# A change to a kernel

A Trainium2 kernel in raw Bass. Each change is traced through the code before it is run; then its result is given, and at the end why.

## The inputs

From the reference program:

~~~python
D_MODEL = 2048
BATCH = 1
SEQ = 256
DEPTH = 2
HEAD_DIM = 128
FOX_HEADS = 8
DSA_HEADS = 8
IDX_HEADS = 16
IDX_DIM = 64
IDX_TOPK_MAX = 256
SWA_HEADS = 32
SWA_KV_HEADS = 4
SWA_HEAD_DIM = 64
SWA_WINDOW = 128
Q_BLOCK = 128
DSA_Q_BLOCK = 64
ROPE_THETA = 10000.0
EPS = 1e-6
NEG = -1e30
FOX_W = FOX_HEADS * HEAD_DIM
DSA_W = DSA_HEADS * HEAD_DIM
SWA_W = SWA_HEADS * SWA_HEAD_DIM
SWA_KV_W = SWA_KV_HEADS * SWA_HEAD_DIM
EVEN_SPLITS = [FOX_W, FOX_W, FOX_W, FOX_W, FOX_HEADS,
               DSA_W, DSA_W, DSA_W, DSA_W,
               IDX_HEADS * IDX_DIM, IDX_DIM, IDX_HEADS]
EVEN_IN = sum(EVEN_SPLITS)
ODD_SPLITS = [SWA_W, SWA_KV_W, SWA_KV_W, SWA_W]
ODD_IN = sum(ODD_SPLITS)
N_EVEN = (DEPTH + 1) // 2
N_ODD = DEPTH // 2
kernel_name = "hybrid_fox_dsa_swa_gated"
_drawn_inputs = setup_inputs
def setup_inputs(seed: int = 0) -> dict:
    key = jax.random.key(seed)
    ks = jax.random.split(key, 13)
    nrm = lambda k, shape, s: jax.random.normal(k, shape, jnp.float32) * s
    gain = lambda k, shape: 1.0 + 0.02 * jax.random.normal(k, shape, jnp.float32)
    return {
        "x": nrm(ks[0], (BATCH, SEQ, D_MODEL), 1.0),
        "norm_even": gain(ks[1], (N_EVEN, D_MODEL)),
        "w_in_even": nrm(ks[2], (N_EVEN, D_MODEL, EVEN_IN), D_MODEL ** -0.5),
        "b_f_even": nrm(ks[3], (N_EVEN, FOX_HEADS), 0.1),
        "g_qk_fox": gain(ks[4], (N_EVEN, 2, HEAD_DIM)),
        "g_qk_dsa": gain(ks[5], (N_EVEN, 2, HEAD_DIM)),
        "g_kidx": gain(ks[6], (N_EVEN, IDX_DIM)),
        "w_out_even": nrm(ks[7], (N_EVEN, FOX_W + DSA_W, D_MODEL), (FOX_W + DSA_W) ** -0.5),
        "norm_odd": gain(ks[8], (N_ODD, D_MODEL)),
        "w_in_odd": nrm(ks[9], (N_ODD, D_MODEL, ODD_IN), D_MODEL ** -0.5),
        "g_qk_swa": gain(ks[10], (N_ODD, 2, SWA_HEAD_DIM)),
        "sinks": nrm(ks[11], (N_ODD, SWA_HEADS), 0.5),
        "w_out_odd": nrm(ks[12], (N_ODD, SWA_W, D_MODEL), SWA_W ** -0.5),
    }
def setup_inputs(seed=0):
    import zlib
    import numpy as np
    out = dict(_drawn_inputs(seed))
    spreads = {}
    factors = {'norm_even': 3.835,
     'b_f_even': 4.288,
     'g_qk_fox': 8.0,
     'g_qk_dsa': 8.0,
     'g_kidx': 6.165,
     'norm_odd': 8.0,
     'g_qk_swa': 8.0,
     'sinks': 33.726}
    for name, (base, spread) in spreads.items():
        noise = np.random.default_rng([zlib.crc32(name.encode()), seed]).standard_normal(out[name].shape)
        drawn = base * np.exp(spread * noise) if base else spread * noise
        out[name] = __import__('jax').numpy.asarray(drawn.astype(out[name].dtype))
    for name, factor in factors.items():
        out[name] = (out[name] * factor).astype(out[name].dtype)
    return out
~~~

## The kernel

This version passes the check below. Parts that the changes do not touch are left out, as marked.

~~~python
from contextlib import ExitStack
import concourse.bass as bass
from concourse import mybir
F32 = mybir.dt.float32
F32R = mybir.dt.float32r
ALU = mybir.AluOpType
ACT = mybir.ActivationFunctionType
AX = mybir.AxisListType
P = 128
T = 2
CW = 512
# ... lines 12 to 17 stand in the diff
SCORES_AT = [1, 4, 7, 10]
FLIP_AT = [3, 6, 9, 12]
PV_AT = [4, 7, 10, 13]
YFLIP_AT = [6, 9, 12, 15]
class Steps:
    def __init__(self, eng, sem):
        self.eng, self.sem, self.n, self.base = eng, sem, 0, 0
    def did(self, instruction):
        instruction.then_inc(self.sem, 1)
        self.n += 1
    def settle(self):
        self.eng.wait_ge(self.sem, self.base + self.n)
    def enter(self, turn, per_turn):
        self.base, self.start, self.per = turn * per_turn, self.n, per_turn
    def leave(self, turns):
        assert self.n - self.start == self.per, (self.sem, self.n - self.start)
        self.n, self.base = self.start + self.per * turns, 0
def hybrid_trunk(nc, x, norm_even, w_in_even, b_f_even, g_qk_fox, g_qk_dsa, g_kidx, w_out_even,
                 norm_odd, w_in_odd, g_qk_swa, sinks, w_out_odd, rope, out):
    D = x.shape[2]
    KT = D // P
    OC = D // CW
    V = KT // VK
# ... lines 41 to 43 left out
    SH, SKV, SD = 32, 4, 64
# ... lines 45 to 53 left out
    GROUP0 = 3
    OUT0 = GROUP0 + 16
    KV = OUT0 + OC
    SWA0 = KV + 1
    OUT1 = SWA0 + 8
    NCH = OUT1 + OC
    OUT_ORDER = ([(0, s) for s in range(6)] + [(1, s) for s in range(6)] + [(0, 6), (0, 7), (1, 6), (1, 7)]
                 + [(c, s) for c in (2, 3) for s in range(8)])
    ctx = ExitStack()
    with ctx:
        def sb(name, shape, dt=F32):
            return ctx.enter_context(nc.sbuf_tensor(name, shape, dt))
        def sem(name):
            return ctx.enter_context(nc.semaphore(name))
# ... lines 68 to 73 left out
        bias = sb("bias", [P, 12, 3 * P])
# ... lines 75 to 78 left out
        sq = sb("sq", [P, T, CW])
        tmp = sb("tmp", [P, T, CW])
        vals = sb("vals", [P, T, CW])
        gate = sb("gate", [P, T, CW])
        qT, kT = sb("qT", [P, 4, T * P]), sb("kT", [P, 4, T * P])
# ... lines 84 to 88 left out
        norms = sb("norms", [P, 2 * KT])
        small = sb("small", [P, 360])
        col = iter(range(0, 360))
        def cols(n):
            a = [next(col) for _ in range(n)][0]
            return small[:, a:a + n]
        one_c = cols(1)
        ssq = cols(8).rearrange("p (t c) -> p t c", t=T)
        ssum = cols(T)
        var, lnv, r0, na, nb, rinv = (cols(16) for _ in range(6))
        rstd, nrstd = cols(T), cols(T)
        negmax = cols(8).rearrange("p (b a t) -> p b a t", b=2, a=2)
# ... lines 101 to 106 stand in the diff
        bf_b = cols(H0)
        zf, nzf, azf, mzf, ezf, lzf, logf = (cols(T * H0).rearrange("p (t h) -> p t h", t=T) for _ in range(7))
        cq = cols(T * H0).rearrange("p (t h) -> p t h", t=T)
        top8 = cols(8)
        ssumq = cols(16)
        spare = cols(1)
        tri = ysb[:, :, :, :].rearrange("p b t n -> p (b t n)")[:, 0:2 * P]
        norm_rows = qT[0:2 * KT, 0, 0:P]
        rope_sb = kT[:, :, :].rearrange("p h n -> p (h n)")[:, 0:T * (HD + SD)].rearrange("p (t n) -> p t n", t=T)
# ... lines 116 to 122 left out
        lf_b = [vals[:, :, :].rearrange("p t (h n) -> p t h n", h=4), gate[:, :, :].rearrange("p t (h n) -> p t h n", h=4)]
        ps_proj = [ctx.enter_context(nc.psum_tensor(f"ps_proj{i}", [P, CW], F32)) for i in range(4)]
        ps_s = ctx.enter_context(nc.psum_tensor("ps_s", [P, CW], F32))
        ps_t = ctx.enter_context(nc.psum_tensor("ps_t", [P, CW], F32))
# ... lines 127 to 133 stand in the diff
        hi_ready, lo_ready, visit_done = sem("hi_ready"), sem("lo_ready"), sem("visit_done")
        chunk_read = sem("chunk_read")
        out_added = sem("out_added")
        consts_ready = sem("consts_ready")
        tables_ready = sem("tables_ready")
        norms_flipped, norms_ready = sem("norms_flipped"), sem("norms_ready")
        x_flipped, xhi_ready, xlo_ready = sem("x_flipped"), sem("xhi_ready"), sem("xlo_ready")
        squares_ready = sem("squares_ready")
        var_ready, root_ready = sem("var_ready"), sem("root_ready")
        rstd_ready = sem("rstd_ready")
        qk_read, qk_normed, qk_swapped, qk_ready = sem("qk_read"), sem("qk_normed"), sem("qk_swapped"), sem("qk_ready")
        qk_flipped, qkT_ready = sem("qk_flipped"), sem("qkT_ready")
        vals_ready, sig_ready, gate_ready = sem("vals_ready"), sem("sig_ready"), sem("gate_ready")
        scores_done, max_ready, prob_ready = sem("scores_done"), sem("max_ready"), sem("prob_ready")
        prob_flipped, probT_ready = sem("prob_flipped"), sem("probT_ready")
        pv_done, y_ready, y_flipped, yhi_ready, ylo_ready = (
            sem("pv_done"), sem("y_ready"), sem("y_flipped"), sem("yhi_ready"), sem("ylo_ready"))
        kv_picked, sinks_picked = sem("kv_picked"), sem("sinks_picked")
        ix_swapped, ix_roped, ix_flipped, ixT_ready = sem("ix_swapped"), sem("ix_roped"), sem("ix_flipped"), sem("ixT_ready")
        ik_swapped, ik_read = sem("ik_swapped"), sem("ik_read")
        logits_done, relu_ready, weighed = sem("logits_done"), sem("relu_ready"), sem("weighed")
        gate_abs, gate_soft, logf_ready, lfb_ready = sem("gate_abs"), sem("gate_soft"), sem("logf_ready"), sem("lfb_ready")
        cq_done, cq_ready, ck_done, ck_read = sem("cq_done"), sem("cq_ready"), sem("ck_done"), sem("ck_read")
        dve_did, act_did, pool_did = sem("dve_did"), sem("act_did"), sem("pool_did")
        w0 = w_in_even[0].rearrange("(k p) n -> p k n", p=P)
        w1 = w_in_odd[0].rearrange("(k p) n -> p k n", p=P)
        wo0 = w_out_even[0].rearrange("(k p) n -> p k n", p=P)
        wo1 = w_out_odd[0].rearrange("(k p) n -> p k n", p=P)
# ... lines 162 to 168 stand in the diff
            turns = 2 * c + s // RAW
            if isinstance(c, int) and c < GROUP0:
                return 16 * (turns + 1) + (16 * (turns - 3) if c == 2 else 0)
            return 16 * (turns + 1) + 32
        def event_of(kind, k=0):
            return {"rstd0": 0, "ik": 1, "even": 2 + k, "rstd1": 10, "kv": 11, "odd": 12 + k}[kind]
# ... lines 175 to 181 stand in the diff
                return sp.dma_start(w_raw[:, s % RAW, :, at:at + width],
                                    src[:, k:k + VK, bass.ds(first_col, width)]).then_inc(w_landed[s % RAW], 16)
            def ring_free(c, s):
                if not isinstance(c, int) or V * c + s >= RAW:
# ... lines 186 to 191 stand in the diff
                        weights(c, s, w0, AF, H0, at=IW)
            with sp.Fori(0, 2) as kind:
                with sp.Fori(0, 2) as half:
                    with sp.Fori(0, 4) as part:
                        for s in range(V):
                            c = kind * 8 + half * 4 + part + GROUP0
                            ring_free(c, s)
                            weights(c, s, w0, kind * DSA + half * CW + part * FW)
            sp.wait_ge(weighed, 9 + 9)
            for c in range(OC):
                sp.dma_start(resid[:, :, c * CW:(c + 1) * CW], x_dram[:, :, c * CW:(c + 1) * CW]).then_inc(resid_landed, 16)
            for v, (c, s) in enumerate(OUT_ORDER):
# ... lines 204 to 217 left out
            for c in range(OC):
                sp.wait_ge(out_added, OC + c + 1)
                sp.dma_start(out_dram[:, :, c * CW:(c + 1) * CW], resid[:, :, c * CW:(c + 1) * CW]).then_inc(out_stored, 16)
            sp.wait_ge(out_stored, 16 * OC)
        @block.tensor
        def _(pe):
            def project(c, s, bank, acts_hi, acts_lo, kt=None, width=CW, first=False, last=False):
                k0 = VK * s if kt is None else kt
                pe.wait_ge(lo_ready, V * c + s + 1)
                for k in range(VK):
                    for t in range(T):
                        o = ps_proj[2 * bank + t][:, 0:width]
                        a_hi = acts_hi[:, k0 + k, t * P:(t + 1) * P]
                        a_lo = acts_lo[:, k0 + k, t * P:(t + 1) * P]
                        h, l = w_hi[:, s % HL, k, 0:width], w_lo[:, s % HL, k, 0:width]
                        nc.tensor.matmul(o, a_hi, h, start=first and k == 0, stop=False)
# ... lines 234 to 249 stand in the diff
                if layer == 0:
                    pe.wait_ge(x_landed[c], 16)
                else:
                    pe.wait_ge(out_added, c + 1)
                if c >= 2:
                    pe.wait_ge(xlo_ready, OC * layer + c - 1)
                for k in range(4):
                    for t in range(T):
                        a = (k % 2) * 2 * P + t * P
                        mm = nc.tensor.transpose(banks[k // 2][:, a:a + P],
                                                 resid[:, t, c * CW + k * P:c * CW + (k + 1) * P], ident[:, :])
                mm.then_inc(x_flipped, 1)
# ... lines 262 to 286 left out
            def flip_prob(n, j, odd):
                pe.wait_ge(prob_ready, n + 1)
                for a in range(2 if odd else 1):
                    bank = (ps_p, ps_s)[a]
# ... lines 291 to 320 left out
            def attention(h, base, group, odd):
# ... lines 322 to 324 left out
                for j in range(4):
                    if h == PV_AT[j]:
                        (pv_odd if odd else pv_even)(base + j, j, group)
                for j in range(4):
                    if h == FLIP_AT[j]:
                        flip_prob(base + j, j, odd)
                for j in range(4):
                    if h == SCORES_AT[j]:
                        (scores_odd if odd else scores_even)(base + j, j, group)
            def output_stage(layer):
# ... lines 335 to 343 stand in the diff
                        pe.wait_ge(ylo_ready, base)
                    if v == 12:
# ... lines 346 to 348 left out
                    if layer == 0 and v == 20:
                        flip_x(1, 0)
                    if layer == 0 and v == 23:
                        flip_x(1, 1)
                    if layer == 0 and v == 29:
                        flip_x(1, 2)
                    project(c0 + v // V, v % V, (c0 + c) % 2, y_hi, y_lo, kt=VK * s, first=s == 0, last=s == 7)
# ... lines 356 to 375 stand in the diff
                        nc.tensor.matmul(ps_o[:, H0:2 * H0], tri[:, P:2 * P], logf[:, 0, :], start=True, stop=False)
                        nc.tensor.matmul(ps_o[:, H0:2 * H0], tri[:, 0:P], logf[:, 1, :], start=False, stop=True)\
                            .then_inc(cq_done, 1)
                    if 5 <= h < 9:
# ... lines 380 to 383 left out
                        bank = (ps_s, ps_t, ps_p, ps_o)[i]
                        for b in range(2):
                            for t in range(T):
                                a = b * 2 * P + t * P
                                mm = nc.tensor.transpose(bank[:, a:a + P], ix[:, t, (2 * i + b) * P:(2 * i + b + 1) * P],
# ... lines 389 to 409 left out
                    if 11 <= h < 19:
# ... lines 411 to 414 left out
                        for a, bank in enumerate((ps_s, ps_p)):
                            r = slice(a * ID, (a + 1) * ID)
                            nc.tensor.matmul(bank[:, 0:P], ixT[r, i, 0:P], ikT[r, 0:P], start=True, stop=True)
                            mm = nc.tensor.matmul(bank[:, P:3 * P], ixT[r, i, P:2 * P], ikT[r, :], start=True, stop=True)
# ... lines 419 to 424 left out
            pe.wait_ge(ck_read, 4)
            with pe.Fori(0, 3) as turn:
# ... lines 427 to 433 stand in the diff
                        if h in (22, 23):
                            flip_qk(turn * 4 + 6 + h - 22, h - 22)
            output_stage(0)
# ... lines 437 to 447 stand in the diff
                        flip_qk(18 + (h - 13) // 2, (h - 13) // 2)
            with pe.Fori(0, 3) as turn:
# ... lines 450 to 456 stand in the diff
            output_stage(1)
        @block.scalar
        def _(act):
            own = Steps(act, act_did)
            def split_hi(c, s, width=CW):
                act.wait_ge(w_landed[s % RAW], landed_count(c, s))
                if not isinstance(c, int) or V * c + s >= HL:
                    act.wait_ge(visit_done, V * c + s - HL + 1)
# ... lines 465 to 474 stand in the diff
                    act.wait_ge(x_landed[c], 16)
                else:
                    act.wait_ge(out_added, c + 1)
                if OC * layer + c:
                    act.wait_ge(squares_ready, OC * layer + c)
                for t in range(T):
                    i = nc.scalar.activation(tmp[:, t, :], resid[:, t, c * CW:(c + 1) * CW], ACT.Square,
                                             accum_out=ssq[:, t, c:c + 1])
                i.then_inc(squares_ready, 1)
                act.wait_ge(x_flipped, OC * layer + c + 1)
# ... lines 485 to 489 left out
            def root(e, n):
# ... lines 491 to 493 left out
                nc.scalar.activation(r0[:, 0:n], lnv[:, 0:n], ACT.Exp, scale=-0.5).then_inc(root_ready, 1)
            def read_index(c):
# ... lines 496 to 498 left out
                width = chunk_width(c)
# ... lines 500 to 502 left out
                i.then_inc(chunk_read, 1)
            def read_qk(c, bank, width, k, settled):
# ... lines 505 to 507 left out
                if settled is not None:
                    act.wait_ge(gate_ready, settled)
                for t in range(T):
                    ps = ps_proj[2 * bank + t][:, 0:width]
                    if width == CW:
                        q_to, s_to = qk[:, t, :], sq[:, t, :]
                    else:
                        q_to, s_to = (b[:, :, :].rearrange("p t n -> p (t n)")[:, t * width:(t + 1) * width] for b in (qk, sq))
                    nc.scalar.activation(q_to, ps, ACT.Copy, scale=rstd[:, t:t + 1])
                    i = nc.scalar.activation(s_to, ps, ACT.Square, scale=rstd[:, t:t + 1])
                i.then_inc(qk_read, 1)
            def copy_marker(to):
                own_i = nc.scalar.activation(lnv[:, 15:16], one_c, ACT.Copy)
                own_i.then_inc(to, 1)
            def read_vals(c, bank, at=0, width=CW):
                act.wait_ge(visit_done, (c + 1) * V)
                for t in range(T):
                    i = nc.scalar.activation(vals[:, t, 0:width], ps_proj[2 * bank + t][:, at:at + width],
                                             ACT.Copy, scale=rstd[:, t:t + 1])
                i.then_inc(vals_ready, 1)
# ... lines 528 to 537 stand in the diff
                nc.scalar.activation(sq[:, :, :], sq[:, :, :], ACT.Exp, scale=-1.0).then_inc(sig_ready, 1)
            def move_qkT(step, half, to):
                act.wait_ge(qk_flipped, step + 1)
                nc.scalar.activation(to[:, 2 * half:2 * half + 2, :].rearrange("p b n -> p (b n)"), ps_t[:, :], ACT.Copy)\
                    .then_inc(qkT_ready, 1)
            def exp_scores(n, j, odd):
                act.wait_ge(max_ready, n + 1)
# ... lines 545 to 555 stand in the diff
                for a in range(2 if odd else 1):
                    i = nc.scalar.activation(probT[:, a, :], (ps_p, ps_s)[a][:, 0:3 * P], ACT.Copy)
                i.then_inc(probT_ready, 1)
            def y_hi_part(n, kt):
                act.wait_ge(y_flipped, n + 1)
                nc.scalar.activation(y_hi[:, kt, :], ps_o[:, 2 * P:4 * P], ACT.Copy).then_inc(yhi_ready, 1)
            def attention(h, base, kt, odd):
# ... lines 563 to 565 left out
                for j in range(4):
                    if h == FLIP_AT[j]:
                        move_probT(base + j, j, odd)
                for j in range(4):
                    if h == SCORES_AT[j]:
                        exp_scores(base + j, j, odd)
# ... lines 572 to 585 stand in the diff
                            if v == at:
                                x_hi_part(1, c)
# ... lines 588 to 595 stand in the diff
                            (flat[:, 4 * HD + ID:4 * HD + ID + 2 * SD],
                             g_qk_swa.rearrange("a b d -> a (b d)")[0].partition_broadcast(P)),
                            (sinks_b, sinks[0].partition_broadcast(P)),
                            (bf_b, b_f_even[0].partition_broadcast(P))):
                act.dma_start(to, src).then_inc(small_landed, 16)
            act.wait_ge(consts_ready, 2)
# ... lines 602 to 608 stand in the diff
            root(event_of("rstd0"), T)
            for c in range(GROUP0):
                for s in range(V):
                    ahead(c, s, chunk_width(c + 1))
                    if c >= 1 and s == 0:
                        read_index(c - 1)
            for part in range(4):
                for s in range(V):
                    h = V * part + s
                    ahead(GROUP0 + part, s)
                    if h == 0:
# ... lines 620 to 624 left out
                        nc.scalar.activation(lzf, ezf, ACT.Ln, bias=one_c).then_inc(gate_soft, 1)
                    if 5 <= h < 9:
                        act.wait_ge(ix_flipped, h - 4)
                        nc.scalar.activation(ixT[:, 2 * (h - 5):2 * (h - 5) + 2, :].rearrange("p b n -> p (b n)"),
                                             (ps_s, ps_t, ps_p, ps_o)[h - 5][:, :], ACT.Copy).then_inc(ixT_ready, 1)
                    if h == 9:
                        act.wait_ge(ix_flipped, 5)
                        nc.scalar.activation(ikT[:, :], ps_t[:, 0:2 * P], ACT.Copy).then_inc(ixT_ready, 1)
# ... lines 633 to 654 left out
                    if h == 3 * V:
                        read_vals(GROUP0 + 2, (GROUP0 + 2) % 2)
                        copy_marker(chunk_read)
            with act.Fori(0, 3) as turn:
                own.enter(turn, 5)
                c0 = turn * 4 + GROUP0 + 4
                for part in range(4):
                    for s in range(V):
                        h = V * part + s
# ... lines 664 to 670 stand in the diff
                            copy_marker(chunk_read)
                        if h == V + 2:
                            root(turn * 2 + event_of("even", 2), 8)
                        if h in (14, 15):
                            move_qkT(turn * 4 + 4 + h - 14, h - 14, qT)
                        if h == 2 * V:
                            read_qk(c0 + 1, (GROUP0 + 1) % 2, CW, turn * 2 + 3, None)
                            copy_marker(chunk_read)
# ... lines 679 to 692 left out
            for part in range(2):
                for s in range(V):
# ... lines 695 to 705 left out
                    if h == V:
                        read_qk(SWA0, 0, CW, 9, None)
                        copy_marker(chunk_read)
                    if h == V + 2:
                        root(event_of("odd", 0), 16)
                    if h in (13, 15):
                        move_qkT(18 + (h - 13) // 2, (h - 13) // 2, qT)
            with act.Fori(0, 3) as turn:
                own.enter(turn, 4)
                c0 = turn * 2 + SWA0 + 2
                for part in range(2):
                    for s in range(V):
                        h = V * part + s
# ... lines 719 to 725 stand in the diff
                        if h == V:
                            read_qk(c0, 0, CW, turn + 10, turn + 5)
                            copy_marker(chunk_read)
                        if h == V + 2:
                            root(turn + event_of("odd", 1), 16)
                        if h in (14, 15):
                            move_qkT(turn * 2 + 20 + h - 14, h - 14, qT)
# ... lines 733 to 735 left out
        def _(dve):
            own = Steps(dve, dve_did)
            v_ = nc.vector
            def split_lo(c, s, width=CW):
                dve.wait_ge(hi_ready, V * c + s + 1)
# ... lines 741 to 750 stand in the diff
                for k in range(4):
                    kt = 4 * c + k
                    i = v_.scalar_tensor_tensor(out=x_lo[:, kt, :], in0=banks[k // 2][:, (k % 2) * 2 * P:(k % 2 + 1) * 2 * P],
                                                scalar=norms[:, KT * layer + kt:KT * layer + kt + 1],
                                                in1=x_hi[:, kt, :], op0=ALU.mult, op1=ALU.subtract)
                i.then_inc(xlo_ready, 1)
            def variance(ss, n, count):
                own.settle()
                v_.tensor_scalar(var[:, 0:n], ss, 1.0 / count, EPS, ALU.mult, ALU.add).then_inc(var_ready, 1)
            def refine(e, n, to):
                dve.wait_ge(var_ready, e + 1)
                dve.wait_ge(root_ready, e + 1)
                own.did(v_.tensor_tensor(na[:, 0:n], r0[:, 0:n], r0[:, 0:n], ALU.mult))
# ... lines 764 to 770 left out
            def stream_rstd(layer):
                dve.wait_ge(squares_ready, OC * (layer + 1))
# ... lines 773 to 775 left out
                v_.tensor_scalar(nrstd, rstd, -1.0, None, ALU.mult).then_inc(rstd_ready, 1)
# ... lines 777 to 784 left out
            def qk_norm(e, nh, dh):
# ... lines 786 to 788 left out
                v_.tensor_tensor(h, h, rinv[:, 0:n].unsqueeze(2).to_broadcast([P, n, dh]), ALU.mult).then_inc(qk_normed, 1)
            def qk_cos(k, nh, dh, table):
                dve.wait_ge(qk_normed, k + 1)
                own.did(v_.tensor_tensor(per_tile(tmp, nh, dh), per_tile(qk, nh, dh),
                                         table.unsqueeze(2).to_broadcast([P, T, nh, dh]), ALU.mult))
            def qk_rope(k, nh, dh, twice=False):
                dve.wait_ge(qk_swapped, k + 1)
                own.settle()
                if twice:
                    to = qk[:, :, :].rearrange("p t (h a d) -> p t h a d", a=2, d=dh)
                    own.did(v_.tensor_tensor(to[:, :, :, 0, :], per_tile(tmp, nh, dh), per_tile(sq, nh, dh), ALU.add))
                    v_.tensor_tensor(to[:, :, :, 1, :], per_tile(tmp, nh, dh), per_tile(sq, nh, dh), ALU.add)\
# ... lines 801 to 809 stand in the diff
                own.did(v_.tensor_tensor(prob[:, j % 2, 0, :], ps_s[:, 0:3 * P], bias[:, slot, :], ALU.subtract))
                own.settle()
                v_.tensor_reduce(negmax[:, j % 2, 0, 0:1], prob[:, j % 2, 0, 0:P], AX.X, ALU.max, negate=True)
                v_.tensor_reduce(negmax[:, j % 2, 0, 1:2], prob[:, j % 2, 0, P:3 * P], AX.X, ALU.max, negate=True)\
                    .then_inc(max_ready, 1)
            def shift_scores_odd(n, j):
                dve.wait_ge(consts_ready, 2)
                dve.wait_ge(scores_done, n + 1)
                own.did(v_.tensor_copy(spare, sink_now[:, 0:1]))
                for a, bank in enumerate((ps_s, ps_t)):
                    for t, r in enumerate((slice(0, P), slice(P, 3 * P))):
                        own.did(v_.tensor_tensor_reduce(prob[:, j % 2, a, r], bank[:, r], mask[:, r], 1.0,
# ... lines 822 to 827 stand in the diff
                dve.wait_ge(pv_done, n + 1)
                na_ = 2 if odd else 1
                if odd:
                    own.did(v_.tensor_tensor(rowsum[:, j % 2, :, :], rowsum[:, j % 2, :, :], esink[:, j % 2, :, :], ALU.add))
# ... lines 832 to 835 left out
                for a in range(na_):
                    for t in range(T):
                        o = a * w
                        i = v_.scalar_tensor_tensor(out=ysb[:, j % 2, t, o:o + w], in0=ps_o[:, t * P + o:t * P + o + w],
                                                    scalar=rsum[:, a, t:t + 1], in1=gate[:, t, j * P + o:j * P + o + w],
                                                    op0=ALU.mult, op1=ALU.mult)
                i.then_inc(y_ready, 1)
            def y_lo_part(n, kt):
                dve.wait_ge(yhi_ready, n + 1)
                v_.tensor_tensor(y_lo[:, kt, :], ps_o[:, 2 * P:4 * P], y_hi[:, kt, :], ALU.subtract).then_inc(ylo_ready, 1)
# ... lines 846 to 858 left out
            def pick_sinks(group):
                v_.tensor_copy(sink_now, sinks_b[:, bass.ds(group * 8, 8)]).then_inc(sinks_picked, 1)
                dve.wait_ge(sinks_picked, group + 1)
            def add_output(layer, c, done):
                dve.wait_ge(visit_done, done)
                if layer == 0 and c == 0:
                    dve.wait_ge(resid_landed, 16 * OC)
                for t in range(T):
                    r = resid[:, t, c * CW:(c + 1) * CW]
                    i = v_.tensor_tensor(r, ps_proj[2 * ((OUT1 if layer else OUT0) + c) % 4 + t][:, :], r, ALU.add)
                i.then_inc(out_added, 1)
# ... lines 870 to 882 stand in the diff
                            add_output(layer, c, V * c0 + at)
                    if layer == 0:
# ... lines 885 to 892 stand in the diff
            stream_rstd(0)
            for c in range(GROUP0):
                for s in range(V):
                    ahead(c, s, chunk_width(c + 1))
            ik = ix[:, :, IK:IK + ID]
            iw = ix[:, :, IWT:IWT + IH]
            for part in range(4):
                for s in range(V):
                    h = V * part + s
                    ahead(GROUP0 + part, s)
                    if h == 0:
# ... lines 904 to 909 stand in the diff
                        variance(ssumq[:, 0:T], T, ID)
                        own.did(v_.tensor_tensor(zf, ix[:, :, IAF:IAF + H0], bf_b.unsqueeze(1).to_broadcast([P, T, H0]), ALU.add))
                        own.settle()
                        own.did(v_.tensor_scalar(nzf, zf, -1.0, None, ALU.mult))
# ... lines 914 to 916 left out
                        own.did(v_.tensor_scalar(iw, iw, IH ** -0.5, None, ALU.mult))
                        refine(event_of("ik"), T, rinv[:, 0:T])
                        for t in range(T):
                            i = v_.tensor_scalar(ikn[:, t, 1, :], ik[:, t, :], rinv[:, t:t + 1], None, ALU.mult)
                            own.did(i)
                        own.settle()
                        v_.tensor_tensor(ikn[:, :, 2, :], ikn[:, :, 1, :], tab64_c[:, 1, :, :], ALU.mult).then_inc(ik_read, 1)
                        dve.wait_ge(gate_soft, 1)
                        v_.tensor_tensor(logf, mzf, lzf, ALU.subtract).then_inc(logf_ready, 1)
# ... lines 926 to 1014 left out
                    if h == 28:
# ... lines 1016 to 1018 left out
                        for j in range(4):
                            own.did(v_.tensor_tensor(bias[:, 8 + j, 0:P], bias[:, 8 + j, 0:P], mask[:, 0:P], ALU.max))
                            i = v_.tensor_tensor(bias[:, 8 + j, 2 * P:3 * P], bias[:, 8 + j, 2 * P:3 * P],
# ... lines 1022 to 1025 left out
            with dve.Fori(0, 3) as turn:
                own.enter(turn, 20)
                c0 = turn * 4 + GROUP0 + 4
                kind = (turn + 1) >> 1
                for part in range(4):
# ... lines 1031 to 1038 stand in the diff
                                qk_variance(turn * 2 + 2 + b, 4, HD)
                            if h == (1 + b) * V + 2:
# ... lines 1041 to 1047 left out
            for s in range(V):
                ahead(KV, s)
# ... lines 1050 to 1054 left out
            for part in range(2):
                for s in range(V):
# ... lines 1057 to 1068 left out
                    if h == V + 2:
                        qk_norm(event_of("odd", 0), 8, SD)
                    if h == V + 3:
                        qk_cos(9, 8, SD, tab64_c[:, 2])
# ... lines 1073 to 1087 stand in the diff
                        if h == V + 2:
                            qk_norm(turn + event_of("odd", 1), 8, SD)
# ... lines 1090 to 1097 left out
        def _(pool):
# ... lines 1099 to 1114 left out
            pool.wait_ge(small_landed, N_SMALL)
# ... lines 1116 to 1119 left out
            def table(tc, ts, at, dh, rope_at, roped=True, gained=True, signal=None):
# ... lines 1121 to 1141 left out
                own.did(last) if signal is None else last.then_inc(signal, 1)
# ... lines 1143 to 1152 left out
            pool.wait_ge(chunk_read, 3)
# ... lines 1154 to 1166 left out
            def swap(k, nh, dh, table):
                pool.wait_ge(qk_normed, k + 1)
                h = dh // 2
                src = qk[:, :, :].rearrange("p t n -> p (t n)")[:, 0:T * nh * dh].rearrange("p (t h d) -> p t h d", t=T, d=dh)
# ... lines 1171 to 1173 left out
                g.tensor_tensor(dst[:, :, :, h:dh], src[:, :, :, 0:h],
                                table[:, :, h:dh].unsqueeze(2).to_broadcast([P, T, nh, h]), ALU.mult).then_inc(qk_swapped, 1)
# ... lines 1176 to 1224 left out
~~~

## The check

Each version is built for the chip and then run in the instruction-level simulator with its race detector on. The run must end, and the outputs must be finite and agree with the reference within bounds. A version can fail by a data race, a semaphore race, a deadlock, NaN or inf, wrong values, a read of memory that it has not written, or a refusal by the build. The simulator fills memory that was never written with NaN and refuses most reads of bytes that still belong to an earlier tile. The race detector takes semaphore waits and drains, with what follows from them, as order. Queue order serves between TensorE's matmuls and transposes, except in the row-tile case below; on another engine it does not order a compute instruction's write after an earlier compute instruction's read, whatever the distance. It also counts as data races, when nothing orders them, two engines on one PSUM bank and 32-partition quadrant, reads included; two matmuls from different row tiles of one tiling mode into one bank and quadrant; and two Pool instructions in which different Q7 cores both read or both write the same 16 partitions, the cores being counted from each operand's start partition. A wait on an engine's compute instruction covers its earlier compute instructions. Most reads of SBUF or PSUM bytes last written under another tensor's name are refused, padding included.

## Change 1, to the kernel above

~~~diff
--- before.py
+++ after.py
@@ -12,6 +12,7 @@
 VK = 2
 RAW = 4
 HL = 4
+LEAD = HL - 1
 EPS = 1e-6
 MASKED = 1e30
 TAKEN = -3e38
@@ -101,6 +102,7 @@
         rowmax = cols(8).rearrange("p (b a t) -> p b a t", b=2, a=2)
         rowsum = cols(8).rearrange("p (b a t) -> p b a t", b=2, a=2)
         esink = cols(8).rearrange("p (b a t) -> p b a t", b=2, a=2)
+        sinkdiff = cols(8).rearrange("p (b a t) -> p b a t", b=2, a=2)
         rsum = cols(4).rearrange("p (a t) -> p a t", a=2)
         sink_now = cols(8)
         sinks_b = cols(SH)
@@ -127,7 +129,7 @@
         ps_p = ctx.enter_context(nc.psum_tensor("ps_p", [P, CW], F32))
         ps_o = ctx.enter_context(nc.psum_tensor("ps_o", [P, CW], F32))
         x_landed = [sem(f"x_landed{c}") for c in range(4)]
-        small_landed = sem("small_landed")
+        small_landed, norms_landed = sem("small_landed"), sem("norms_landed")
         resid_landed = sem("resid_landed")
         w_landed = [sem(f"w_landed{i}") for i in range(RAW)]
         out_stored = sem("out_stored")
@@ -162,7 +164,7 @@
         x_dram = x[0].rearrange("(t p) d -> p t d", p=P)
         out_dram = out[0].rearrange("(t p) d -> p t d", p=P)
         rope_dram = rope.rearrange("(t p) d -> p t d", p=P)
-        N_SMALL = 16 * 9
+        N_SMALL = 16 * 7
         def chunk_width(c):
             return (IW, IW, IW + H0)[c] if isinstance(c, int) and c < GROUP0 else CW
         def landed_count(c, s):
@@ -175,7 +177,7 @@
         block = ctx.enter_context(nc.Block())
         @block.sync
         def _(sp):
-            for c in range(OC):
+            def load_x(c):
                 sp.dma_start(resid[:, :, c * CW:(c + 1) * CW], x_dram[:, :, c * CW:(c + 1) * CW]).then_inc(x_landed[c], 16)
             def weights(c, s, src, first_col, width=CW, at=0, k_tile=None):
                 k = VK * s if k_tile is None else k_tile
@@ -186,6 +188,8 @@
                     sp.wait_ge(lo_ready, V * c + s - RAW + 1)
             for c in range(GROUP0):
                 for s in range(V):
+                    if c == 0 and s < OC:
+                        load_x(s)
                     ring_free(c, s)
                     weights(c, s, w0, IQ + IW * c, IW)
                     if c == GROUP0 - 1:
@@ -234,16 +238,11 @@
                         nc.tensor.matmul(o, a_hi, l, start=False, stop=False)
                         mm = nc.tensor.matmul(o, a_lo, h, start=False, stop=last and k == VK - 1)
                 mm.then_inc(visit_done, 1)
-            def chunk_visit(c, s, bank, layer, width=CW):
-                if s == 0:
-                    if not isinstance(c, int) or c >= 2:
-                        act_chunks = c - 1 if layer == 0 else c - 1 - OC
-                        if isinstance(c, int) and c in (KV, SWA0):
-                            pe.wait_ge(out_added, c - KV + OC - 1)
-                        else:
-                            pe.wait_ge(chunk_read, act_chunks)
-                if isinstance(c, int) and (c in (0, KV)) and s % 2 == 0:
-                    pe.wait_ge(xlo_ready, OC * layer + s // 2 + 1)
+            def chunk_visit(c, s, bank, free=None, width=CW):
+                if s == 0 and free is not None:
+                    pe.wait_ge(*free)
+                if isinstance(c, int) and c in (0, KV) and s % 2 == 0:
+                    pe.wait_ge(xlo_ready, (OC if c else 0) + s // 2 + 1)
                 project(c, s, bank, x_hi, x_lo, width=width, first=s == 0, last=s == V - 1)
             def flip_x(layer, c):
                 banks = (ps_s, ps_t) if c % 2 == 0 else (ps_p, ps_o)
@@ -335,9 +334,10 @@
                 c0 = OUT1 if layer else OUT0
                 base = 16 * layer + 12
                 for v, (c, s) in enumerate(OUT_ORDER):
-                    if v < 12 and v % 6 == 0:
-                        if layer == 0 or c < 2:
-                            pe.wait_ge(chunk_read, (19 if layer == 0 else 28) - 1 + c)
+                    if v == 0:
+                        pe.wait_ge(chunk_read, 20 if layer else 15)
+                    if v == 6:
+                        pe.wait_ge(gate_ready, 4 * layer + 4)
                     if s == 0 and c >= 2:
                         pe.wait_ge(out_added, OC * layer + c - 1)
                     if v == 0:
@@ -356,20 +356,21 @@
                     if v < 12:
                         attention(v, base, 3, layer == 1)
             pe.wait_ge(consts_ready, 1)
-            pe.wait_ge(small_landed, N_SMALL)
+            pe.wait_ge(norms_landed, 2 * 16)
             nc.tensor.transpose(ps_proj[3][:, 0:2 * KT], norm_rows, ident[0:2 * KT, 0:2 * KT]).then_inc(norms_flipped, 1)
-            for c in range(OC):
+            for c in range(2):
                 flip_x(0, c)
             for c in range(GROUP0):
                 for s in range(V):
-                    if c == 1 and s == 0:
-                        pe.wait_ge(norms_ready, 1)
-                    chunk_visit(c, s, c % 2, 0, chunk_width(c))
+                    if c == 0 and s in (1, 2):
+                        flip_x(0, s + 1)
+                    free = (None, (norms_ready, 1), (chunk_read, 1))[c]
+                    chunk_visit(c, s, c % 2, free, chunk_width(c))
             pe.wait_ge(consts_ready, 2)
             for part in range(4):
                 for s in range(V):
                     h = V * part + s
-                    chunk_visit(GROUP0 + part, s, (GROUP0 + part) % 2, 0)
+                    chunk_visit(GROUP0 + part, s, (GROUP0 + part) % 2, (chunk_read, (2, 3, 4, 5)[part]))
                     if h == 3:
                         pe.wait_ge(logf_ready, 1)
                         nc.tensor.matmul(ps_o[:, 0:H0], tri[:, 0:P], logf[:, 0, :], start=True, stop=True)
@@ -427,7 +428,9 @@
                 for part in range(4):
                     for s in range(V):
                         h = V * part + s
-                        chunk_visit(turn * 4 + part + GROUP0 + 4, s, (GROUP0 + part) % 2, 0)
+                        free = ((chunk_read, turn * 3 + 6), (gate_ready, turn + 1), (chunk_read, turn * 3 + 7),
+                                (chunk_read, turn * 3 + 8))[part]
+                        chunk_visit(turn * 4 + part + GROUP0 + 4, s, (GROUP0 + part) % 2, free)
                         attention(h, turn * 4, turn, False)
                         if h in (14, 15):
                             flip_qk(turn * 4 + 4 + h - 14, h - 14)
@@ -437,11 +440,11 @@
             for s in range(V):
                 if s == 5:
                     flip_x(1, 3)
-                chunk_visit(KV, s, KV % 2, 1)
+                chunk_visit(KV, s, KV % 2, (out_added, OC - 1))
             for part in range(2):
                 for s in range(V):
                     h = V * part + s
-                    chunk_visit(SWA0 + part, s, part, 1)
+                    chunk_visit(SWA0 + part, s, part, ((out_added, OC), (chunk_read, 16))[part])
                     if h in (5, 6):
                         flip_qk(16 + h - 5, h - 5)
                     if h in (13, 15):
@@ -450,7 +453,7 @@
                 for part in range(2):
                     for s in range(V):
                         h = V * part + s
-                        chunk_visit(turn * 2 + part + SWA0 + 2, s, part, 1)
+                        chunk_visit(turn * 2 + part + SWA0 + 2, s, part, ((chunk_read, turn + 17), (gate_ready, turn + 5))[part])
                         attention(h, turn * 4 + 16, turn, True)
                         if h in (14, 15):
                             flip_qk(turn * 2 + 20 + h - 14, h - 14)
@@ -465,10 +468,10 @@
                 nc.scalar.activation(w_hi[:, s % HL, :, 0:width], w_raw[:, s % RAW, :, 0:width], ACT.Copy)\
                     .then_inc(hi_ready, 1)
             def ahead(c, s, next_width=CW):
-                if s < V - 2:
-                    split_hi(c, s + 2, chunk_width(c))
+                if s < V - LEAD:
+                    split_hi(c, s + LEAD, chunk_width(c))
                 else:
-                    split_hi(c + 1, s + 2 - V, next_width)
+                    split_hi(c + 1, s + LEAD - V, next_width)
             def x_hi_part(layer, c):
                 banks = (ps_s, ps_t) if c % 2 == 0 else (ps_p, ps_o)
                 if layer == 0:
@@ -528,10 +531,8 @@
             def read_gate(c, bank):
                 act.wait_ge(visit_done, (c + 1) * V)
                 for t in range(T):
-                    ps = ps_proj[2 * bank + t][:, :]
-                    nc.scalar.activation(gate[:, t, :], ps, ACT.Copy, scale=rstd[:, t:t + 1])
-                    i = nc.scalar.activation(sq[:, t, :], ps, ACT.Exp, scale=nrstd[:, t:t + 1])
-                    own.did(i)
+                    own.did(nc.scalar.activation(sq[:, t, :], ps_proj[2 * bank + t][:, :], ACT.Exp, scale=nrstd[:, t:t + 1]))
+            def sigmoid():
                 own.settle()
                 own.did(nc.scalar.activation(sq[:, :, :], sq[:, :, :], ACT.Ln, bias=one_c))
                 own.settle()
@@ -545,11 +546,10 @@
                 for a in range(2 if odd else 1):
                     for t in range(T):
                         r = (slice(0, P), slice(P, 3 * P))[t]
-                        if odd:
-                            nc.scalar.activation(esink[:, j % 2, a, t:t + 1], sink_now[:, 2 * j + a:2 * j + a + 1], ACT.Exp,
-                                                 bias=negmax[:, j % 2, a, t:t + 1])
                         i = nc.scalar.activation(prob[:, j % 2, a, r], prob[:, j % 2, a, r], ACT.Exp,
                                                  bias=negmax[:, j % 2, a, t:t + 1], accum_out=rowsum[:, j % 2, a, t:t + 1])
+                if odd:
+                    i = nc.scalar.activation(esink[:, j % 2, :, :], sinkdiff[:, j % 2, :, :], ACT.Exp)
                 i.then_inc(prob_ready, 1)
             def move_probT(n, j, odd):
                 act.wait_ge(prob_flipped, n + 1)
@@ -572,14 +572,15 @@
             def output_stage(layer):
                 c0 = OUT1 if layer else OUT0
                 for v in range(len(OUT_ORDER)):
-                    if not (layer and v >= len(OUT_ORDER) - 2):
+                    if not (layer and v >= len(OUT_ORDER) - LEAD):
                         ahead(c0 + v // V, v % V)
                     if v == 0:
                         read_gate(c0 - 1, (c0 - 1) % 2)
-                        copy_marker(chunk_read)
+                    if v == 2:
+                        sigmoid()
                     if layer and v == 1:
                         act.wait_ge(sinks_picked, 4)
-                    for h in ((v,) if v < 12 else (12, 13) if v == 12 else (14, 15) if v == 13 else ()):
+                    for h in ((v,) if v < 12 else range(12, 16) if v == 12 else ()):
                         attention(h, 16 * layer + 12, 12, layer == 1)
                     if layer == 0:
                         for c, at in enumerate((20, 23, 29)):
@@ -588,8 +589,9 @@
             flat = qk[:, :, :].rearrange("p t n -> p (t n)")
             act.preload_act_table_set("natural_log_exp_and_others")
             for to, src in ((qT[0:KT, 0, 0:P], norm_even[0].rearrange("(k p) -> k p", p=P)),
-                            (qT[KT:2 * KT, 0, 0:P], norm_odd[0].rearrange("(k p) -> k p", p=P)),
-                            (rope_sb, rope_dram),
+                            (qT[KT:2 * KT, 0, 0:P], norm_odd[0].rearrange("(k p) -> k p", p=P))):
+                act.dma_start(to, src).then_inc(norms_landed, 16)
+            for to, src in ((rope_sb, rope_dram),
                             (flat[:, 0:2 * HD], g_qk_fox.rearrange("a b d -> a (b d)")[0].partition_broadcast(P)),
                             (flat[:, 2 * HD:4 * HD], g_qk_dsa.rearrange("a b d -> a (b d)")[0].partition_broadcast(P)),
                             (flat[:, 4 * HD:4 * HD + ID], g_kidx[0].partition_broadcast(P)),
@@ -602,7 +604,7 @@
             act.wait_ge(norms_flipped, 1)
             nc.scalar.activation(norms[:, :], ps_proj[3][:, 0:2 * KT], ACT.Copy).then_inc(norms_ready, 1)
             act.wait_ge(norms_ready, 1)
-            for s in range(2):
+            for s in range(LEAD):
                 split_hi(0, s, IW)
             for c in range(OC):
                 x_hi_part(0, c)
@@ -664,7 +666,8 @@
                         ahead(c0 + part, s)
                         if h == 0:
                             read_gate(c0 - 1, (GROUP0 + 3) % 2)
-                            copy_marker(chunk_read)
+                        if h == 2:
+                            sigmoid()
                         attention(h, turn * 4, turn * 4, False)
                         if h == V:
                             read_qk(c0, GROUP0 % 2, CW, turn * 2 + 2, turn + 1)
@@ -719,7 +722,8 @@
                         ahead(c0 + part, s)
                         if h == 0:
                             read_gate(c0 - 1, 1)
-                            copy_marker(chunk_read)
+                        if h == 2:
+                            sigmoid()
                         if h == 1:
                             act.wait_ge(sinks_picked, turn + 1)
                         attention(h, turn * 4 + 16, turn * 4, True)
@@ -741,10 +745,10 @@
                 v_.tensor_tensor(w_lo[:, s % HL, :, 0:width], w_raw[:, s % RAW, :, 0:width],
                                  w_hi[:, s % HL, :, 0:width], ALU.subtract).then_inc(lo_ready, 1)
             def ahead(c, s, next_width=CW):
-                if s < V - 2:
-                    split_lo(c, s + 2, chunk_width(c))
+                if s < V - LEAD:
+                    split_lo(c, s + LEAD, chunk_width(c))
                 else:
-                    split_lo(c + 1, s + 2 - V, next_width)
+                    split_lo(c + 1, s + LEAD - V, next_width)
             def x_lo_part(layer, c):
                 banks = (ps_s, ps_t) if c % 2 == 0 else (ps_p, ps_o)
                 dve.wait_ge(xhi_ready, OC * layer + c + 1)
@@ -801,9 +805,12 @@
                         .then_inc(qk_ready, 1)
                 else:
                     v_.tensor_tensor(heads(qk, nh, dh), heads(tmp, nh, dh), heads(sq, nh, dh), ALU.add).then_inc(qk_ready, 1)
-            def make_gate(k):
+            def make_gate(k, bank):
                 dve.wait_ge(sig_ready, k + 1)
-                v_.tensor_tensor(gate[:, :, :], gate[:, :, :], sq[:, :, :], ALU.mult).then_inc(gate_ready, 1)
+                for t in range(T):
+                    i = v_.scalar_tensor_tensor(out=gate[:, t, :], in0=ps_proj[2 * bank + t][:, :], scalar=rstd[:, t:t + 1],
+                                                in1=sq[:, t, :], op0=ALU.mult, op1=ALU.mult)
+                i.then_inc(gate_ready, 1)
                 dve.wait_ge(gate_ready, k + 1)
             def shift_scores_even(n, j, slot):
                 dve.wait_ge(scores_done, n + 1)
@@ -822,6 +829,9 @@
                                                         sink_now[:, 2 * j + a:2 * j + a + 1], ALU.subtract, ALU.max,
                                                         rowmax[:, j % 2, a, t:t + 1]))
                 own.settle()
+                own.did(v_.tensor_tensor(sinkdiff[:, j % 2, :, :],
+                                         sink_now[:, 2 * j:2 * j + 2].unsqueeze(2).to_broadcast([P, 2, T]),
+                                         rowmax[:, j % 2, :, :], ALU.subtract))
                 v_.tensor_scalar(negmax[:, j % 2, :, :], rowmax[:, j % 2, :, :], -1.0, None, ALU.mult).then_inc(max_ready, 1)
             def make_y(n, j, odd):
                 dve.wait_ge(prob_ready, n + 1)
@@ -870,13 +880,13 @@
             def output_stage(layer):
                 c0 = OUT1 if layer else OUT0
                 for v in range(len(OUT_ORDER)):
-                    if not (layer and v >= len(OUT_ORDER) - 2):
+                    if not (layer and v >= len(OUT_ORDER) - LEAD):
                         ahead(c0 + v // V, v % V)
-                    if v == 0:
-                        make_gate(3 + 4 * layer)
+                    if v == 3:
+                        make_gate(3 + 4 * layer, (c0 - 1) % 2)
                     if layer and v == 0:
                         pick_sinks(3)
-                    for h in ((v,) if v < 12 else (12, 13) if v == 12 else (14, 15) if v == 13 else ()):
+                    for h in ((v,) if v < 12 else range(12, 16) if v == 12 else ()):
                         attention(h, 16 * layer + 12, 8, 12, layer == 1)
                     for c, at in enumerate((14, 16, 24)):
                         if v == at:
@@ -885,8 +895,7 @@
                         for c, at in enumerate((20, 23, 29)):
                             if v == at:
                                 x_lo_part(1, c)
-            dve.wait_ge(small_landed, N_SMALL)
-            for s in range(2):
+            for s in range(LEAD):
                 split_lo(0, s, IW)
             for c in range(OC):
                 x_lo_part(0, c)
@@ -904,6 +913,7 @@
                         dve.wait_ge(chunk_read, 3)
                         dve.wait_ge(consts_ready, 2)
                         dve.wait_ge(tables_ready, 1)
+                        dve.wait_ge(small_landed, N_SMALL)
                         own.did(v_.tensor_tensor(ikn[:, :, 0, :], ik, ik, ALU.mult))
                         own.settle()
                         own.did(v_.tensor_reduce(ssumq[:, 0:T], ikn[:, :, 0, :], AX.X, ALU.add))
@@ -1031,8 +1041,8 @@
                     for s in range(V):
                         h = V * part + s
                         ahead(c0 + part, s)
-                        if h == 0:
-                            make_gate(turn)
+                        if h == 3:
+                            make_gate(turn, (GROUP0 + 3) % 2)
                         attention(h, turn * 4, turn * 4, turn * 4, False)
                         for b in range(2):
                             if h == (1 + b) * V + 1:
@@ -1073,15 +1083,16 @@
                     if h == V + 4:
                         qk_rope(9, 8, SD)
             with dve.Fori(0, 3) as turn:
-                own.enter(turn, 34)
+                own.enter(turn, 38)
                 c0 = turn * 2 + SWA0 + 2
                 for part in range(2):
                     for s in range(V):
                         h = V * part + s
                         ahead(c0 + part, s)
                         if h == 0:
-                            make_gate(turn + 4)
                             pick_sinks(turn)
+                        if h == 3:
+                            make_gate(turn + 4, 1)
                         attention(h, turn * 4 + 16, 0, turn * 4, True)
                         if h == V + 1:
                             qk_variance(turn + 10, 8, SD)
~~~

### Trace

1. Hunks in order.
- LEAD = 3 is added.
- sinkdiff takes 8 columns of small.
- norms_landed is added, and N_SMALL becomes 16*7.
- SP's x loads move between the first weight loads.
- chunk_visit takes an explicit `free` pair.
- output_stage waits become chunk_read 15/20 and gate_ready 4/8.
- PE flips x parts 2 and 3 inside chunk 0, and every chunk_visit call gets a `free` argument.
- ACT: ahead uses LEAD, read_gate keeps only the Exp into sq, sigmoid() moves to h == 2, the sink exp reads sinkdiff, attention 12..15 runs at v == 12, the small loads are split over two semaphores, and gate markers go.
- DVE: ahead uses LEAD, make_gate reads PSUM at h == 3, sinkdiff is computed, the small_landed wait moves to part 0 h == 0, and the odd count goes from 34 to 38.

2. Space in small. one_c to nrstd takes 1+8+2+96+4 = 111. negmax, rowmax, rowsum, esink and sinkdiff bring 151. rsum 155, sink_now 163, sinks_b 195, bf_b 203, seven gate tables 315, cq 331, top8 339, ssumq 355, spare 356. The limit is 360, so the printed allocations fit.

3. Ring slots. At global visit n, split_hi handles n+3, slot (n-1)%4, and waits `visit_done, V*c + s - HL + 1`, which is n. Visits 0..n-1 are then done, so the slot's last reader has finished. n=1 writes visit 4 into slot 0 after visit 0. split_lo waits for hi_ready n+4, so it inherits that order. The raw slot is refilled after lo_ready of the visit four earlier, unchanged. Widths: the prelude splits visits 0..2 at IW, and chunk 2's tail uses chunk_width(3)=CW. The last stage skips v >= 29, since v=28 already splits visit 31.

4. Does the first stage deadlock? ACT splits 0..2, then does x_hi 0 and 1. PE flips 0 and 1, and visit 0 waits for xlo_ready 1 and lo_ready 1, both available. At s=1 PE flips part 2 after xlo_ready 1, so ps_s and ps_t are drained. At s=2 it flips part 3 after xlo_ready 2. Visit 2 needs lo_ready 3, given by the prelude. Visit 3 needs lo_ready 4, which comes after x_lo 3 and stream_rstd; both depend only on flips already issued before visit 2. Visits 4 and 6 wait for xlo 3 and 4. No cycle. SP's order x0, w0, x1, w1 meets no ring wait in the first four.

5. Do norms and small data stay ordered? Two norm loads give norms_landed 32, and PE waits 2*16. Seven remain: rope, fox, dsa, kidx, swa, sinks, bias, so 112 is right. DVE's early work reads norms after xhi_ready, behind ACT's norms_ready wait. bf_b is first read after `dve.wait_ge(small_landed, N_SMALL)`. Pool keeps its own wait. qk is rewritten by ACT at h=8, after visits whose lo splits DVE issued behind that wait. What read_index and the views in the omitted lines alias cannot be checked.

6. chunk_read recount. Index reads give 3, then chunks 3, 4, 5 give 6. Chunks 3..6 need 2, 3, 4, 5: chunk 4 needs chunk 2's read, value 3, and chunk 6 needs chunk 4's, value 5. Turn 0: chunk 7 needs chunk 5 (6), chunk 8 needs gate chunk 6 (gate_ready 1), chunk 9 needs chunk 7 (7), chunk 10 needs chunk 8 (8). Turn 1 starts at 9, turn 2 at 12, the end is 15. These equal turn*3+6, +7, +8.

7. Later counts. OUT0=19 uses bank 1, last used by chunk 17, value 15. Chunk 20 uses bank 0, gate chunk 18, gate_ready 4. KV=23 follows chunk 21, out_added 3, and SWA0=24 follows 22, out_added 4. Chunk 25 follows KV: the old formula gave 20 and four gate markers are gone, so 16. SWA0's own read gives 17, which chunk 26 needs. Chunk 27 needs gate_ready 5. After three turns chunk_read is 20, used by chunk 32, and chunk 33 waits for gate_ready 8. All fit.

8. Is the PSUM gate read safe? DVE waits for sig_ready, which follows both ACT Exp reads, so the two readers do not meet in one bank. The next matmul into that pair waits for gate_ready, which covers DVE and, through sig_ready, ACT. make_gate's banks are 0, (c0-1)%2 = 0 or 1, and 1, matching read_gate. One input is PSUM and the other SBUF, with a [P,1] scalar, which is legal for VectorE, and the output is fp32. As the Trainium skill says under VectorE, program order alone does not make a same-engine read of fresh data safe; rstd is instead covered by the chain rstd, ACT Exp, sig_ready, DVE wait. That ACT waits on rstd_ready before its first scaled read is in an omitted line.

9. Gate and sq reuse. gate is now written by DVE over bytes DVE read in make_y. Between them PE waited for y_ready in its flips, then visits, then ACT, then sig_ready, so the write is ordered. In turn 0 gate also held lf_b; ACT's step-2 split waits for visits issued after PE's `ck_read, 4`. sq is rewritten at h=V under the gate_ready wait of turn+1 or turn+5. For SWA0 the chain passes through PE's gate_ready 4. ACT counts stay 2 Exp + 1 Ln, so 5 and 4 hold.

10. sinkdiff. Shape [P,2,T], with a from sink_now[2j+a] and t broadcast. It is written after settle, before the max_ready increment, and ACT waits max_ready before reading. Step j+2 rewrites it after make_y(j) waited prob_ready, incremented by the esink instruction, the reader. The same wait covers DVE's rowmax reread. exp(sink - rowmax) equals the old value, and rowmax is seeded with sink, so it cannot overflow. Four jobs per turn add 4: 34 to 38.

11. Does the longer lead cycle? ACT or DVE step n now requires visit n-1, so PE before visit n-1 may not need their step n. Attention: scores at 1, exp at 1, flip at 3, move at 3, PV at 4, all within reach. make_gate at step 3 needs ACT step 2, and PE asks for it at 8 or 6. In the output stage, steps 14 and 15 at v=13 would need visit 12, but `range(12, 16) if v == 12` only needs visit 11. add_output at v=14 waits for visit count 14, the same as ahead. Layer 1 flips at 20, 23 and 29 come before their projects.

12. KV: PE flips part 3 before visit 5, and visit 6 needs xlo_ready 8. ACT and DVE steps 5 or 6 would serve it, while step 7 would cycle. The step is in an omitted line, so it stays open.

13. Weighing: every printed count, slot and order closes. The riskiest new access is DVE's read of ps_proj in make_gate, closed by `(gate_ready, turn + 1)` on PE and sig_ready before it. Remaining doubt is the omitted schedule around KV and the early aliases. The forecast is a pass.

Verdict before the run: it passes the check (chance of passing: 82 in 100).

### Result

The version passed the check.

## Why change 1 passed

A near version deadlocked:

~~~text
DeadlockException: Deadlock detected!
simulate(): machine quiescent with 52 timeline(s) still parked — deadlock:
  core 0 I-3865: parked on SemWait { wait: SyncWait { sync_type: semaphore, id: 121, ant_name: Some("x_flipped"), wait_mode: sem_ge_imm, wait_value: Some(4), wait_reg: None }, receive_overhead_ns: 8 }
  core 0 I-5210: parked on SemWait { wait: SyncWait { sync_type: semaphore, id: 122, ant_name: Some("xhi_ready"), wait_mode: sem_ge_imm, wait_value: Some(4), wait_reg: None }, receive_overhead_ns: 7 }
[cut]
~~~

From that version to this one:

~~~diff
--- before.py
+++ after.py
@@ -363,6 +363,6 @@
             for c in range(GROUP0):
                 for s in range(V):
-                    if c == 0 and s in (2, 4):
-                        flip_x(0, s // 2 + 1)
+                    if c == 0 and s in (1, 2):
+                        flip_x(0, s + 1)
                     free = (None, (norms_ready, 1), (chunk_read, 1))[c]
                     chunk_visit(c, s, c % 2, free, chunk_width(c))
~~~

The tightest place is the start. The preludes, `for s in range(LEAD)`, split only visits 0, 1 and 2. DVE reaches `split_lo` for visit 3 only in its first `ahead`, after all four `x_lo_part(0, c)` calls and `stream_rstd(0)`. PE's visit 3 waits for `lo_ready` 4, so both remaining flips must be issued before that visit.

The passing code does this with `if c == 0 and s in (1, 2)` and `flip_x(0, s + 1)`: part 2 precedes visit 1 and part 3 precedes visit 2. Besides the load of their own part, they wait for `xlo_ready` 1 and 2, which need no flip beyond the two issued before the loop.

The near version put part 3 before visit 4, behind visit 3. PE then waits for `lo_ready` 4. ACT waits in `x_hi_part(0, 3)` for `x_flipped` 4, and DVE in `x_lo_part(0, 3)` for `xhi_ready` 4. The last two are the printed parked waits. The message does not tie ids to engines, and PE's wait is not in the printed part, so its place in the cycle is likely, read from the code.

The deciding rule comes from the code: each engine issues its stream in order, and a wait blocks every later instruction, including the flip that would satisfy it. Nothing was run on a chip.

The trace in hindsight. The forecast was right. Step 4 decided it: it places both flips before visit 2's matmuls, and names visit 3's `lo_ready` 4 as lying behind x_lo 3, the exact edge on which the near version stops. Step 12 left open where ACT and DVE serve part 3 of the second layer; the pass shows no deadlock there, though the lines remain unprinted. Step 5's aliases, step 8's `rstd_ready` wait on ACT, and in steps 9 and 10 PE's `y_ready` wait and the place of `make_y` in DVE's `attention`, rested on left-out lines; the pass leaves no failure from them in the simulator.

To carry over. When a kernel moves producer steps in between consumer visits and changes how many visits are prepared in advance, find the first visit outside the prelude and check that every instruction of the consumer's queue on which its preparation depends is issued before that visit.
